# A change to a kernel

A Trainium2 kernel in Tile. Each change is traced through the code before it is run; then its result is given, and at the end why.

## The inputs

From the reference program:

~~~python
D_MODEL = 1024
BATCH = 1
SEQ = 512
DEPTH = 2
N_A_LAYERS = DEPTH // 2
N_B_LAYERS = DEPTH - N_A_LAYERS
EPS = 1e-6
NEG_INF = -1e30
GDN_QK_HEADS = 8
GDN_V_HEADS = 16
GDN_HEAD_DIM = 128
GDN_QK_DIM = GDN_QK_HEADS * GDN_HEAD_DIM
GDN_V_DIM = GDN_V_HEADS * GDN_HEAD_DIM
GDN_CONV_DIM = 2 * GDN_QK_DIM + GDN_V_DIM
GDN_IN_DIM = GDN_CONV_DIM + GDN_V_DIM + 2 * GDN_V_HEADS
GDN_CONV_WIDTH = 4
GDN_CHUNK = 64
SWA_Q_HEADS = 16
SWA_KV_HEADS = 4
SWA_GROUP = SWA_Q_HEADS // SWA_KV_HEADS
SWA_HEAD_DIM = 64
SWA_WINDOW = 128
SWA_BLOCK = 128
REL_BUCKETS = 32
REL_MAX_DISTANCE = 128
D_FF = 2816
FFN_CONV_WIDTH = 3
kernel_name = 'hybrid_gdn_swa_yoco'
_drawn_inputs = setup_inputs
def setup_inputs(seed: int = 0) -> dict:
    key = jax.random.key(seed)
    ks = jax.random.split(key, 24)
    f32 = jnp.float32
    def nrm(k, shape, scale):
        return jax.random.normal(k, shape, f32) * scale
    def gain(k, shape):
        return 1.0 + 0.02 * jax.random.normal(k, shape, f32)
    dt = jnp.exp(jax.random.uniform(ks[5], (N_A_LAYERS, GDN_V_HEADS), f32,
                                    minval=math.log(1e-3), maxval=math.log(1e-1)))
    return {
        'x': nrm(ks[0], (BATCH, SEQ, D_MODEL), 1.0),
        'a_norm_w': gain(ks[1], (N_A_LAYERS, D_MODEL)),
        'a_w_in': nrm(ks[2], (N_A_LAYERS, D_MODEL, GDN_IN_DIM), D_MODEL ** -0.5),
        'a_conv_w': nrm(ks[3], (N_A_LAYERS, GDN_CONV_WIDTH, GDN_CONV_DIM), GDN_CONV_WIDTH ** -0.5),
        'a_a_log': jnp.log(jax.random.uniform(ks[4], (N_A_LAYERS, GDN_V_HEADS), f32,
                                              minval=1.0, maxval=16.0)),
        'a_dt_bias': dt + jnp.log(-jnp.expm1(-dt)),
        'a_out_norm_w': gain(ks[6], (N_A_LAYERS, GDN_HEAD_DIM)),
        'a_w_out': nrm(ks[7], (N_A_LAYERS, GDN_V_DIM, D_MODEL), GDN_V_DIM ** -0.5),
        'kv_norm_w': gain(ks[8], (D_MODEL,)),
        'w_kv': nrm(ks[9], (D_MODEL, 2 * SWA_KV_HEADS * SWA_HEAD_DIM), D_MODEL ** -0.5),
        'b_norm_w': gain(ks[10], (N_B_LAYERS, D_MODEL)),
        'b_w_q': nrm(ks[11], (N_B_LAYERS, D_MODEL, SWA_Q_HEADS * SWA_HEAD_DIM), D_MODEL ** -0.5),
        'b_sinks': nrm(ks[12], (N_B_LAYERS, SWA_Q_HEADS), 0.5),
        'b_w_o': nrm(ks[13], (N_B_LAYERS, SWA_Q_HEADS * SWA_HEAD_DIM, D_MODEL),
                     (SWA_Q_HEADS * SWA_HEAD_DIM) ** -0.5),
        'rel_bias_table': nrm(ks[14], (REL_BUCKETS, SWA_Q_HEADS), 0.5),
        'ffn_norm_w': gain(ks[15], (DEPTH, D_MODEL)),
        'ffn_w_up': nrm(ks[16], (DEPTH, D_MODEL, 2 * D_FF), D_MODEL ** -0.5),
        'ffn_conv_w': nrm(ks[17], (DEPTH, FFN_CONV_WIDTH, 2 * D_FF), FFN_CONV_WIDTH ** -0.5),
        'ffn_conv_b': nrm(ks[18], (DEPTH, 2 * D_FF), 0.02),
        'ffn_w_down': nrm(ks[19], (DEPTH, D_FF, D_MODEL), D_FF ** -0.5),
        'final_norm_w': gain(ks[20], (D_MODEL,)),
    }
def setup_inputs(seed=0):
    import zlib
    import numpy as np
    out = dict(_drawn_inputs(seed))
    spreads = {}
    factors = {'a_out_norm_w': 4.357,
     'kv_norm_w': 8.0,
     'b_norm_w': 8.0,
     'b_sinks': 64.0,
     'ffn_norm_w': 2.879,
     'ffn_conv_b': 3.022,
     'final_norm_w': 8.722}
    for name, (base, spread) in spreads.items():
        noise = np.random.default_rng([zlib.crc32(name.encode()), seed]).standard_normal(out[name].shape)
        drawn = base * np.exp(spread * noise) if base else spread * noise
        out[name] = jnp.asarray(drawn.astype(out[name].dtype))
    for name, factor in factors.items():
        out[name] = (out[name] * factor).astype(out[name].dtype)
    return out
~~~

## The kernel

This version passes the check below. Parts that the changes do not touch are left out, as marked.

~~~python
from contextlib import ExitStack
import concourse.bass as bass
import concourse.tile as tile
from concourse import mybir
from concourse.masks import make_identity
from concourse._compat import with_exitstack
F32 = mybir.dt.float32
F32R = mybir.dt.float32r
BF16 = mybir.dt.bfloat16
AF = mybir.ActivationFunctionType
ALU = mybir.AluOpType
AX = mybir.AxisListType
PSUM = bass.MemoryType.PSUM
DRAM = bass.MemoryType.DRAM
P = 128
T = 512
NC = T // P
D = 1024
KD = D // P
EPS = 1e-6
NEG = -1e30
HQK = 8
HV = 16
DFF = 2816
NF = DFF // P
ORDER = [
# ... lines 27 to 32 left out
SHIFT = {"R": 6, "B": -28, "g": -40, "K": -1, "N": 7, "C": -2, "P": -3}
# ... lines 34 to 60 left out
):
    nc = tc.nc
    V, S, G, PE, SP = nc.vector, nc.scalar, nc.gpsimd, nc.tensor, nc.sync
    cp = ctx.enter_context(tc.tile_pool(name="const", bufs=1))
    cp.tile([P, 40], F32, name="gap_x")
    dp = ctx.enter_context(tc.tile_pool(name="scratch", bufs=1, space=DRAM))
    cnt = [0]
    def nm(s):
        cnt[0] += 1
        return f"{s}_{cnt[0]}"
    wpool = ctx.enter_context(tc.tile_pool(name="weights", bufs=1, side="right"))
    psum = ctx.enter_context(tc.tile_pool(name="ps", bufs=1, space=PSUM))
    BANKS = {"d": 3, "g": 2, "s": 2, "p": 1}
    main = ctx.enter_context(tc.tile_pool(name="main", bufs=1))
    PAIRS = {"sy": 4, "nt": 2, "kT": 2, "qT": 2, "at": 2, "ktok": 2, "vt": 2, "pz": 2, "m32": 1}
    ROWS = {
        "xh": 8,
        "xl": 8,
        "acc": 2,
        "sz": 2,
        "va": 2,
        "dt": 4,
        "ol": 1,
        "zl": 1,
# ... lines 85 to 88 left out
        "p6s": 1,
        "gr": 1,
        "f": 3,
    }
    def row(tag, dt=F32, n=T):
        return main.tile([P, n], dt, tag=tag, bufs=ROWS[tag], name=nm(tag))
    def pair(tag, dt=F32):
        return main.tile([P, 2, T], dt, tag=tag, bufs=PAIRS[tag], name=nm(tag))
    def bank(tag):
        return psum.tile([P, T], F32, tag=tag, bufs=BANKS[tag], name=nm(tag))
    def const(shape, dt=F32, s="c"):
        return cp.tile(list(shape), dt, name=nm(s))
    def load_stage(w, r0, kt, c0):
        st = wpool.tile([P, 8, 256], F32, tag="stage", bufs=2, name=nm("stage"))
        SP.dma_start(st[:, :kt, :], tiles_of(w, r0, kt, c0))
        return st
    def tiles_of(w, r0, kt, c0):
        return w[r0 : r0 + kt * P, c0 : c0 + 256].rearrange("(k p) c -> p k c", p=P)
    def cast(st, kt, half, m=P):
        hi = wpool.tile([P, 8, P], F32R, tag="whi", bufs=3, name=nm("whi"))
        lo = wpool.tile([P, 8, P], F32R, tag="wlo", bufs=3, name=nm("wlo"))
        src = st[:, :kt, half * P : half * P + m]
        S.copy(hi[:, :kt, :m], src)
        V.tensor_tensor(lo[:, :kt, :m], src, hi[:, :kt, :m].bitcast(F32), op=ALU.subtract)
        return hi, lo
    def load_rows(w, tags):
        rows = [row(t)[:].rearrange("p (k c) -> p k c", k=2) for t in tags]
        for i, r in enumerate(rows):
            SP.dma_start(r, tiles_of(w, 2 * i * P, 2, 0))
        return rows
    def cast_rows(rows, half):
        w = weights()
        for i, r in enumerate(rows):
            cast_to(w, 2 * i, r[:, :, half * P : half * P + P])
        return w
    def weights():
        return [wpool.tile([P, 8, P], F32R, tag=t, bufs=3, name=nm(t)) for t in ("whi", "wlo")]
    def cast_to(w, at, src):
        n = src.shape[1]
        hi, lo = [t[:, at : at + n, :] for t in w]
        S.copy(hi, src)
        V.tensor_tensor(lo, src, hi.bitcast(F32), op=ALU.subtract)
    def mm3(ps, w, kt, xh, xl, first=True, last=True, m=P):
        hi, lo = w
        done = []
        for k in range(kt):
            PE.matmul(ps, hi[:, k, :m], xh[k], start=first and k == 0, stop=False)
            PE.matmul(ps, hi[:, k, :m], xl[k][:], start=False, stop=False)
            done.append(PE.matmul(ps, lo[:, k, :m], xh[k], start=False, stop=last and k == kt - 1))
        return done
    def split(src, hi, lo):
        S.copy(hi[:], src)
        V.tensor_tensor(lo[:], src, hi[:].bitcast(F32), op=ALU.subtract)
    def split_scaled(src, col, hi, lo):
        S.activation(hi[:], src, AF.Identity, scale=col)
        V.scalar_tensor_tensor(lo[:], src, col, hi[:].bitcast(F32), op0=ALU.mult, op1=ALU.subtract)
    def behind(later, earlier):
        info = mybir.DependencyInfo(mybir.DependencyClass.NoSync, mybir.DependencyReason.DATA)
        tc.add_manual_dep(later.ins, earlier.ins.name, info, reason="order of issue")
    def together(makes, *after):
        first = None
        for make in makes:
            if first is None:
                first = make()
                for a in after:
                    behind(first, a)
            else:
                with tc.high_priority(JUMP):
                    behind(make(), first)
    JUMP = 4000000
    def turn_row(ps, src, *after):
        cut = [slice(c * P, (c + 1) * P) for c in range(NC)]
        together([lambda cs=cs: PE.transpose(ps[:, cs], src[:, cs], ident[:]) for cs in cut], *after)
    xs = []
    for c in range(NC):
        xt = main.tile([P, D], F32, tag="sy", bufs=4, name=nm("xt"))
        SP.dma_start(xt[:], x[0, c * P : (c + 1) * P, :])
        xs.append(xt)
    win = a_w_in[0]
    first = wpool.tile([P, 8, 256], F32, tag="stage", bufs=2, name=nm("stage"))
    for i in range(2):
        cs = slice(HQK * P + i * P, HQK * P + (i + 1) * P)
        SP.dma_start(first[:, :, i * P : (i + 1) * P], win[:, cs].rearrange("(k p) c -> p k c", p=P))
    held_stage = {HQK * P: first}
    ident = const([P, P], s="ident")
    make_identity(nc, ident[:])
    identr = const([P, P], F32R, s="identr")
    S.copy(identr[:], ident[:])
    ones = const([P, P], s="ones")
    V.memset(ones[:], 1.0)
    epsc = const([P, 1], s="eps")
    V.memset(epsc[:], EPS)
    onec = ones[:, 0:1]
    warm = const([P, 1], s="warm")
    S.activation(warm[:], epsc[:], AF.Sqrt)
    def columns(parts, n, s, q=SP, tag="acc", place="g"):
        st = row(tag, n=P)
        r = 0
        for ap in parts:
            k = ap.shape[0]
            q.dma_start(st[r : r + k, :], ap)
            r += k
        ps = bank(place)
        PE.transpose(ps[:, :n], st[:n, :], ident[:n, :n])
        t = const([P, n], s=s)
        V.tensor_copy(t[:], ps[:, :n])
        return t
# ... lines 196 to 207 left out
    NA, NFFN, NKV, NB, CB = 0, 8, 24, 32, 40
    for c in range(NC):
        junk = main.tile([P, D], F32, tag="nt", bufs=2, name=nm("junk"))
        r = const([P, 1], s="rx")
        S.activation(junk[:], xs[c], AF.Square, accum_out=r[:])
        S.activation(r[:], r[:], AF.Sqrt, bias=epsc[:, 0:1], scale=1.0 / D)
        V.reciprocal(r[:], r[:])
        V.tensor_scalar(xs[c][:], xs[c][:], r[:, 0:1], None, op0=ALU.mult)
    xh, xl = [], []
    for k in range(KD):
        ps = bank("g") if k % 2 else bank("s")
        for c in range(NC):
            PE.transpose(ps[:, c * P : (c + 1) * P], xs[c][:, k * P : (k + 1) * P], ident[:])
        h, l = row("xh", F32R), row("xl", F32R)
        split_scaled(ps[:], norm_c[:, NA + k : NA + k + 1], h, l)
# ... lines 223 to 225 left out
    def conv_silu(ps, t, o):
        acc = row("acc")
        S.activation(acc[:], ps[:], AF.Identity, scale=cw_c[:, 96 + t : 97 + t])
        for d in range(1, 4):
            col = cw_c[:, 32 * (3 - d) + t : 32 * (3 - d) + t + 1]
            V.scalar_tensor_tensor(acc[:, d:], ps[:, : T - d], col, acc[:, d:], op0=ALU.mult, op1=ALU.add)
        S.activation(o, acc[:], AF.Silu)
        return o
    st = [{} for _ in range(4)]
    passes = {}
    def project(c0, i):
        if c0 not in held_stage:
            held_stage[c0] = load_stage(win, 0, 8, c0)
        ps = bank("d")
        passes[c0 + P * i] = mm3(ps[:], cast(held_stage[c0], 8, i), KD, xh, xl)
        return ps
    def key_proj(g, i):
        if i == 0:
            st[g]["k"] = pair("kT")
        conv_silu(project(HQK * P + 256 * g, i), 8 + 2 * g + i, st[g]["k"][:, i, :])
    key_proj(0, 0)
    wpool.tile([P, 120], F32, tag="gap", bufs=1, name="gap_w")
    QKV = 2 * HQK * P + HV * P
    gst = wpool.tile([P, 8, 256], F32, tag="stage", bufs=2, name=nm("gst"))
# ... lines 250 to 252 left out
    S.dma_start(gst[:, :, 32:48], win[:, c_b + 16 : c_b + 32].rearrange("(k p) c -> p k c", p=P))
    gw = cast(gst, KD, 0, m=48)
    gps = bank("d")
    mm3(gps[:48, :], gw, KD, xh, xl, m=48)
    gp16 = const([48, 2], s="gp16")
    SP.dma_start(gp16[32:48, 0:1], a_a_log.rearrange("a h -> h a"))
    SP.dma_start(gp16[32:48, 1:2], a_dt_bias.rearrange("a h -> h a"))
    nega = const([48, 1], s="nega")
    S.activation(nega[32:48, :], gp16[32:48, 0:1], AF.Exp)
    V.tensor_scalar(nega[32:48, :], nega[32:48, :], -1.0, None, op0=ALU.mult)
    R = row("sz")
    G.memset(R[0:80, :], 0.0)
    dtb = gp16[32:48, 1:2]
    sp_a = row("va")
    S.activation(R[0:16, :], gps[0:16, :], AF.Sigmoid)
    S.activation(sp_a[32:48, :], gps[32:48, :], AF.Abs, bias=dtb)
    S.activation(sp_a[32:48, :], sp_a[32:48, :], AF.Exp, scale=-1.0)
    S.activation(sp_a[32:48, :], sp_a[32:48, :], AF.Ln, bias=ones[32:48, 0:1])
    sp_r = row("va")
    S.activation(sp_r[32:48, :], gps[32:48, :], AF.Relu, bias=dtb)
    V.tensor_tensor(sp_a[32:48, :], sp_a[32:48, :], sp_r[32:48, :], op=ALU.add)
    V.tensor_scalar(sp_r[32:48, :], sp_a[32:48, :], nega[32:48, 0:1], None, op0=ALU.mult)
    for c in range(NC):
        cs = slice(c * P, (c + 1) * P)
        V.tensor_tensor_scan(R[32:48, cs], ones[32:48, 0:P], sp_r[32:48, cs], 0.0, op0=ALU.mult, op1=ALU.add)
    for c in range(NC):
        cs = slice(c * P, (c + 1) * P)
        V.tensor_scalar(
            R[64:80, cs], R[32:48, cs], -1.0, R[32:48, c * P + P - 1 : c * P + P], op0=ALU.mult, op1=ALU.add
        )
    gr = row("gr", F32R)[:, :]
    G.memset(gr.bitcast(F32), 0.0)
    S.copy(gr[0:16, :], R[32:48, :])
    ghi2 = row("sz", F32R)
    S.copy(ghi2[32:48, :], R[32:48, :])
    V.tensor_tensor(gr[32:48, :], R[32:48, :], ghi2[32:48, :].bitcast(F32), op=ALU.subtract)
    sk = const([P, 16], s="sk")
    G.memset(sk[:], 0.0)
    G.affine_select(sk[:], sk[:], pattern=[[-1, 16]], compare_op=ALU.not_equal, fill=1.0, base=0, channel_multiplier=1)
    G.affine_select(sk[:], sk[:], pattern=[[-1, 16]], compare_op=ALU.not_equal, fill=1.0, base=-32, channel_multiplier=1)
    skr = const([P, 16], F32R, s="skr")
    S.copy(skr[:], sk[:])
    mneg = row("acc", n=P)
    G.memset(mneg[:], 0.0)
    G.affine_select(
        mneg[:],
        mneg[:],
        pattern=[[1, P]],
        compare_op=ALU.is_ge,
        fill=-(2.0**100),
        base=0,
        channel_multiplier=-1,
    )
    mnegr = const([P, P], F32R, s="mnegr")
    S.copy(mnegr[:], mneg[:])
    gtp = bank("g")
    turned_gates = [
        PE.transpose(gtp[:, c * 80 : c * 80 + 80], R[0:80, c * P : (c + 1) * P], ident[0:80, 0:80])
        for c in range(NC)
    ]
    gt = const([P, NC, 80], s="gt")
    S.copy(gt[:], gtp[:, 0 : NC * 80].rearrange("p (c r) -> p c r", c=NC))
    def hc(ap):
        return ap.rearrange("p c h -> p h c")
    beta_t, gc_t, gd_t = hc(gt[:, :, 0:16]), hc(gt[:, :, 32:48]), hc(gt[:, :, 64:80])
    ngc = const([P, 16, NC], s="ngc")
    V.tensor_scalar(ngc[:], gc_t, -1.0, None, op0=ALU.mult)
    egc = const([P, 16, NC], s="egc")
    S.activation(egc[:], gc_t, AF.Exp)
    negegc = const([P, 16, NC], s="negegc")
    V.tensor_scalar(negegc[:], egc[:], -1.0, None, op0=ALU.mult)
    egd = const([P, 16, NC], s="egd")
    S.activation(egd[:], gd_t, AF.Exp)
    gl16 = const([P, 16, NC], s="gl16")
    V.tensor_tensor(gl16[:], gc_t, gd_t, op=ALU.add)
    egl = const([P, 16, NC], s="egl")
    S.activation(egl[:], gl16[:], AF.Exp)
    Xg = main.tile([P, 4, T], F32, tag="Xg", bufs=1, name="Xg")
    G.memset(Xg[:], 0.0)
    pz = [pair("pz")[:, 0, 0:256] for _ in range(2)]
    tmp6 = row("p6s")
    sso = const([P, 16, NC], s="sso")
    f_c = const([P, 16, NC], s="fc")
    sse = const([P, 2, 8, NC], s="sse")
    nk = const([P, 8, NC], s="nk")
    rk2 = const([P, 8, NC], s="rk2")
    brk = const([P, 16, NC], s="brk")
    kap = const([P, 16, NC], s="kap")
    nd = dp.tile([4, 4, NC, 4, 32, 32], F32, name="nd")
    td = dp.tile([4, 4, NC, 4, 32, 32], F32, name="td")
    od = dp.tile([4, P, NC, T], F32, name="od")
    zd = dp.tile([HV, P, T], F32, name="zd")
    yd = dp.tile([HV, P, T], F32, name="yd")
# ... lines 346 to 358 left out
    def key_norms(g):
        pr = slice(2 * g, 2 * g + 2)
        st[g]["kk"] = pair("m32")
        for i in range(2):
            kT = st[g]["k"][:, i, :]
            ps = bank("g")
            cut = [slice(c * P, (c + 1) * P) for c in range(NC)]
            together([lambda cs=cs: PE.matmul(ps[:, cs], kT[:, cs], kT[:, cs], start=True, stop=True) for cs in cut])
            S.copy(st[g]["kk"][:, i, :], ps[:])
            diag = row("va")
            d3 = diag[:].rearrange("p (c t) -> p c t", c=NC)
            V.tensor_tensor(
                d3,
                ps[:].rearrange("p (c t) -> p c t", c=NC),
                ident[:].unsqueeze(1).to_broadcast([P, NC, P]),
                op=ALU.mult,
            )
            V.tensor_reduce(sse[:, 0, 2 * g + i, :], d3, axis=AX.X, op=ALU.add)
        V.tensor_scalar(sse[:, 0, pr, :], sse[:, 0, pr, :], EPS, None, op0=ALU.add)
        V.reciprocal(rk2[:, pr, :], sse[:, 0, pr, :])
        S.activation(nk[:, pr, :], sse[:, 0, pr, :], AF.Sqrt)
        for i in range(2):
            hs = slice(4 * g + 2 * i, 4 * g + 2 * i + 2)
            V.tensor_tensor(
                brk[:, hs, :],
                beta_t[:, hs, :],
                rk2[:, 2 * g + i : 2 * g + i + 1, :].to_broadcast([P, 2, NC]),
                op=ALU.mult,
            )
            V.tensor_tensor(kap[:, hs, :], brk[:, hs, :], egd[:, hs, :], op=ALU.mult)
    def key_products(g, i):
        st[g]["nt", i] = pair("nt")
        for j in range(2):
            hh = 2 * i + j
            h = 4 * g + hh
            ps = bank("g")
            PE.matmul(ps[:], skr[:, h : h + 1].to_broadcast([P, P]), gr, start=True, stop=False)
            PE.matmul(
                ps[:].rearrange("p (c t) -> p c t", c=NC),
                identr[:],
                mnegr[:].unsqueeze(1).to_broadcast([P, NC, P]),
                start=False,
                stop=True,
            )
            dt = row("dt")
            for c in range(NC):
                cs = slice(c * P, (c + 1) * P)
                S.activation(dt[:, cs], ps[:, cs], AF.Exp, bias=ngc[:, h, c : c + 1])
            d3 = dt[:].rearrange("p (c t) -> p c t", c=NC)
            V.tensor_tensor(d3, d3, brk[:, h, :].unsqueeze(2).to_broadcast([P, NC, P]), op=ALU.mult)
            nt = st[g]["nt", i][:, j, :]
            V.tensor_tensor(nt, st[g]["kk"][:, i, :], dt[:], op=ALU.mult)
            for b in range(4):
                bs = slice(32 * b, 32 * b + 32)
                SP.dma_start(
                    nd[g, hh, :, b, :, :].rearrange("n s c -> s n c"),
                    nt[bs, :].rearrange("p (n c) -> p n c", n=NC)[:, :, bs],
                )
            st[g]["dt", hh] = dt
    def query_proj(g, i):
        if i == 0:
            st[g]["q"] = pair("qT")
        conv_silu(project(256 * g, i), 2 * g + i, st[g]["q"][:, i, :])
    def query_norms(g):
        for i in range(2):
            ps = bank("g")
            junk = row("va")
            turn_row(ps, st[g]["q"][:, i, :])
            for c in range(NC):
                cs = slice(c * P, (c + 1) * P)
                S.activation(junk[:, cs], ps[:, cs], AF.Square, accum_out=sse[:, 1, 2 * g + i, c : c + 1])
        pr = slice(2 * g, 2 * g + 2)
        V.tensor_scalar(sse[:, 1, pr, :], sse[:, 1, pr, :], EPS, None, op0=ALU.add)
    def query_products(g, i):
        pq = bank("g")
        k, q = st[g]["k"][:, i, :], st[g]["q"][:, i, :]
        cut = [slice(c * P, (c + 1) * P) for c in range(NC)]
        together([lambda cs=cs: PE.matmul(pq[:, cs], k[:, cs], q[:, cs], start=True, stop=True) for cs in cut])
        at = pair("at")
        for j in range(2):
            V.tensor_tensor(at[:, j, :], pq[:], st[g]["dt", 2 * i + j][:], op=ALU.mult)
            st[g]["at", 2 * i + j] = at[:, j, :]
    def key_tokens(g, i):
        ps = bank("g")
        turn_row(ps, st[g]["k"][:, i, :])
        kt = pair("ktok")
        for j in range(2):
            V.tensor_tensor(
                kt[:, j, :].rearrange("p (c t) -> p c t", c=NC),
                ps[:].rearrange("p (c t) -> p c t", c=NC),
                kap[:, 4 * g + 2 * i + j, :].unsqueeze(2).to_broadcast([P, NC, P]),
                op=ALU.mult,
            )
            st[g]["kt", 2 * i + j] = kt[:, j, :]
    def value_proj(g, hh):
        i, j = hh // 2, hh % 2
        v = row("va")
        conv_silu(project(2 * HQK * P + 512 * g + 256 * i, j), 16 + 4 * g + hh, v[:])
        if j == 0:
            st[g]["vt", i] = pair("vt")
        ps = bank("g")
        turn_row(ps, v)
        vt = st[g]["vt", i][:, j, :]
        for c in range(NC):
            cs = slice(c * P, (c + 1) * P)
            S.activation(vt[:, cs], ps[:, cs], AF.Copy, scale=nk[:, 2 * g + i, c : c + 1])
        st[g]["v", hh] = vt
    def solve(g, part):
        if part == 0:
            N = main.tile([64, 32, 32], F32, tag="sy", bufs=4, name=nm("sN"))
            Tm = main.tile([64, 32, 32], F32, tag="sy", bufs=4, name=nm("sT"))
# ... lines 470 to 474 left out
        N, Tm = st[g]["N"], st[g]["T"]
        for s in range(8 * part, min(8 * part + 8, 31)):
            n, m = 31 - s, s + 1
            tv = tmp6[0:64, : n * m].rearrange("p (a b) -> p a b", a=n)
            V.tensor_tensor(
                tv,
                N[:, s, s + 1 : 32].unsqueeze(2).to_broadcast([64, n, m]),
                Tm[:, s : s + 1, 0:m].to_broadcast([64, n, m]),
                op=ALU.mult,
            )
# ... lines 485 to 494 left out
    def levels(g, pr):
        Yt = pair("sy")
        X = Xg[:, 2 * pr : 2 * pr + 2, :]
# ... lines 498 to 503 left out
        for c in range(8):
            ks = slice(32 * c, 32 * c + 32)
            PE.matmul(p1[32:64, ks], n4[0:32, c, 32:64], x4[0:32, c, 0:32], start=True, stop=True)
            PE.matmul(p1[96:128, ks], n4[64:96, c, 96:128], x4[64:96, c, 64:96], start=True, stop=True)
        S.copy(z[32:64, :], p1[32:64, 0:256])
        S.copy(z[96:128, :], p1[96:128, 0:256])
        p3 = bank("s")
        for c in range(8):
            ks = slice(32 * c, 32 * c + 32)
            PE.matmul(p3[32:64, ks], y4[32:64, c, 32:64], z[32:64, ks], start=True, stop=True)
            PE.matmul(p3[64:96, ks], z[96:128, ks], y4[96:128, c, 96:128], start=True, stop=True)
            PE.matmul(p3[0:32, ks], z[32:64, ks], y4[32:64, c, 32:64], start=True, stop=True)
        blocks = lambda ps, r: ps[r : r + 32, 0:256].rearrange("p (n j) -> p n j", n=8)
        V.tensor_scalar(x4[32:64, :, 0:32], blocks(p3, 32), -1.0, None, op0=ALU.mult)
        V.tensor_scalar(y4[0:32, :, 32:64], blocks(p3, 0), -1.0, None, op0=ALU.mult)
        V.tensor_scalar(y4[64:96, :, 96:128], blocks(p3, 64), -1.0, None, op0=ALU.mult)
        half = lambda c: slice(64, 128) if c % 2 == 0 else slice(0, 64)
        other = lambda c: half(c + 1)
        w64 = lambda c: slice(64 * (c // 2), 64 * (c // 2) + 64)
        p6 = bank("p")
        for c in range(8):
            PE.matmul(p6[half(c), w64(c)], n4[0:64, c, 64:128], x4[0:64, c, 0:64], start=True, stop=True)
        p6s = tmp6
        for c in range(2):
            S.copy(p6s[64:128, 256 * c : 256 * c + 256], p6[half(c), 0:256])
        p7 = bank("s")
        for c in range(8):
            k = 256 * (c % 2) + 64 * (c // 2)
            PE.matmul(p7[other(c), w64(c)], p6s[64:128, k : k + 64], y4[64:128, c, 64:128], start=True, stop=True)
        for c in range(2):
            yb = y4[0:64, c : 8 : 2, 64:128]
# ... lines 535 to 539 left out
    def scan(g, c):
        w = st[g]
        S0 = w.get("S")
        cs = slice(c * P, (c + 1) * P)
        hj = [(h, slice(h * P, (h + 1) * P)) for h in range(4)]
        last = []
# ... lines 546 to 616 left out
    def gate_proj(h):
        ps = project(QKV + 256 * (h // 2), h % 2)
        sz = row("sz")
        S.activation(sz[:], ps[:], AF.Silu)
        SP.dma_start(zd[h], sz[:])
# ... lines 622 to 639 left out
    rb = dp.tile([16, 384], F32, name="rb")
    sink = const([P, 16], s="sink")
    nsink = const([P, 16], s="nsink")
    def bias_rows():
        SP.dma_start(sink[:], b_sinks[0:1, :].to_broadcast([P, 16]))
        V.tensor_scalar(nsink[:], sink[:], -1.0, None, op0=ALU.mult)
        oh_t = row("gr")
        SP.dma_start(oh_t[0:32, 0:P], onehot)
        SP.dma_start(oh_t[0:32, P : P + 16], rel_bias_table)
        rp = bank("g")
        PE.matmul(rp[0:16, 0:P], oh_t[0:32, P : P + 16], oh_t[0:32, 0:P], start=True, stop=True)
        rv = row("zl")
        V.memset(rv[0:16, 0:384], NEG)
        V.tensor_copy(rv[0:16, P - 1 : 2 * P - 1], rp[0:16, 0:P])
        SP.dma_start(rb[:], rv[0:16, 0:384])
    JOBS = {
# ... lines 656 to 669 left out
    base = tc.cur_priority
# ... lines 671 to 687 left out
    ROLES = {
# ... lines 689 to 702 left out
    YROLE = ["kT", "qT", "nt", "nt", "sy", "sy", "kT", "qT", "sy", "sy", "at", "at", "ktok", "ktok", "vt", "vt"]
    turn = {}
    def nxt(role, tags):
        turn[role] = turn.get(role, -1) + 1
        return tags[turn[role] % len(tags)]
    def r2(role, dt=F32):
        return row(nxt(role, ROLES[role]), dt)
    def wide(role):
        return pair(nxt("wide", YROLE), F32R)
    def third_stage():
        return main.tile([P, 6, 256], F32, tag="st3", bufs=1, name=nm("st3"))
# ... lines 714 to 725 left out
    h4 = main.tile([P, 4, T], F32, tag="Xg", bufs=1, name="h4")
# ... lines 727 to 733 left out
    xrows += [row("f")[:] for _ in range(2)]
    for m in range(KD):
        x3 = xrows[m].rearrange("p (c e) -> p c e", c=NC)
        SP.dma_start(x3, x[0, :, m * P : (m + 1) * P].rearrange("(c p) e -> p c e", p=P))
        pt = bank("g")
        turn_row(pt, xrows[m])
        S.copy(hT[m], pt[:])
    for m2 in range(KD // 2):
        sts = [load_stage(a_w_out[0], 1024 * u, 8, 256 * m2) for u in range(2)]
        for j in range(2):
            m = 2 * m2 + j
            ps = bank("d")
            for u in range(2):
# ... lines 747 to 749 left out
    def rstd_cols(h):
        acc = None
        for k in range(KD):
            sq = r2("sum" if acc is None else "hsq")
            S.activation(sq[:], h[k], AF.Square)
            if acc is None:
                acc = sq
            else:
                V.tensor_tensor(acc[:], acc[:], sq[:], op=ALU.add)
        ps = bank("g")
        for c in range(NC):
            PE.matmul(ps[:, c : c + 1], acc[:, c * P : (c + 1) * P], onec, start=True, stop=True)
        rt = const([P, NC], s="rt")
        S.activation(rt[:], ps[:, 0:NC], AF.Sqrt, bias=epsc[:, 0:1], scale=1.0 / D)
        V.reciprocal(rt[:], rt[:])
        return rt
    def rstd_rows(h):
        rt = rstd_cols(h)
        dg = third_stage()[:, 0:2, :].rearrange("p k c -> p (k c)")
        V.tensor_tensor(
            dg[:].rearrange("p (c t) -> p c t", c=NC),
            ident[:].unsqueeze(1).to_broadcast([P, NC, P]),
            rt[:].unsqueeze(2).to_broadcast([P, NC, P]),
            op=ALU.mult,
        )
        ps = bank("g")
        PE.matmul(ps[:], ones[:], dg[:], start=True, stop=True)
        r = r2("rstd")
        S.copy(r[:], ps[:])
        return r
    def normed(h, off):
        xh, xl = [], []
        for k in range(KD):
            a, b = r2("xh", F32R), r2("xl", F32R)
            split_scaled(h[k], norm_c[:, off + k : off + k + 1], a, b)
            xh.append(a)
            xl.append(b)
        return xh, xl
    def ffn(l, h, last=False):
# ... lines 789 to 791 left out
        def tap(j, t):
            i = j * 2 * NF + t
            return fcw[l][:, i : i + 1] if i < 128 else onw_c[:, 4 * l + i - 128 : 4 * l + i - 127]
        def up(w, t, tag):
            ps = bank("d")
            mm3(ps[:], w, KD, uh, ul)
            u = r2("u")
            V.tensor_tensor(u[:], ps[:], rs[:], op=ALU.mult)
            acc = r2(tag)
            b = CB + 2 * NF * l + t
            S.activation(acc[:], u[:], AF.Identity, bias=norm_c[:, b : b + 1], scale=tap(2, t))
            for d in (1, 2):
                V.scalar_tensor_tensor(
                    acc[:, d:], u[:, : T - d], tap(2 - d, t), acc[:, d:], op0=ALU.mult, op1=ALU.add
                )
            return acc
        for t0, t1 in ((0, 12), (12, NF)):
            plain = last and t1 == NF
# ... lines 810 to 815 left out
                sv = load_stage(wup, 0, 8, DFF + t * P)
                f = []
                for j in range(2):
                    a = up(cast(sg, 8, j), t + j, "ga")
                    S.activation(a[:], a[:], AF.Silu)
                    b = up(cast(sv, 8, j), NF + t + j, "va")
                    V.tensor_tensor(b[:], a[:], b[:], op=ALU.mult)
                    f.append(b)
                sevens.append(forms(*f, rows, plain))
            n = len(sevens)
            parts = (range(0, 3), range(3, n))
            todo = []
            for m2 in range(KD // 2):
                srcs = [tiles_of(wdn, (t0 + 2 * r[0]) * P, 2 * len(r), 256 * m2) for r in parts]
                sts = [down_stage(src) for src in srcs]
                if not (plain and m2 == KD // 2 - 1):
                    todo.append(seven_products(sts, srcs, parts, sevens, h_pairs[m2], m2 % 2))
                    if m2 == 1:
                        advance(todo, "0 1 0")
                    elif m2 > 1:
                        advance(todo, f"{m2 - 2} {m2 - 1} {m2} ")
                    if m2 == KD // 2 - 1:
                        advance(todo, f"{m2 - 1} {m2} {m2}")
                    continue
                advance(todo, f"{m2 - 2} {m2 - 1} {m2 - 1}")
                xs2 = [x for f in sevens for x in (f["f0"], f["f1"])]
                def last_mm(ps, ws, ts, u):
                    r = parts[u]
                    for i, k in enumerate(range(2 * r[0], 2 * r[-1] + 2)):
                        (hi, lo), (xhi, xlo) = ws[u], xs2[k]
                        PE.matmul(ps, hi[:, i, :], xhi[:, ts], start=k == 0, stop=False)
                        PE.matmul(ps, hi[:, i, :], xlo[:, ts], start=False, stop=False)
                        PE.matmul(ps, lo[:, i, :], xhi[:, ts], start=False, stop=k == 2 * n - 1)
                ws = [cast(sts[u], 2 * len(parts[u]), 0) for u in range(2)]
                ps = bank("d")
                for u in range(2):
                    last_mm(ps[:], ws, slice(0, T), u)
                V.tensor_tensor(h[KD - 2], h[KD - 2], ps[:], op=ALU.add)
                ws = [cast(sts[u], 2 * len(parts[u]), 1) for u in range(2)]
                final(h, lambda ps, ts, u: last_mm(ps, ws, ts, u))
    HALF = [slice(0, 256), slice(256, 512)]
    def form_rows():
        for _ in range(len(YROLE)):
            w = wide("G")
            yield w[:, 0, :]
            yield w[:, 1, :]
        for tag in ("S", "S", "us", "f", "f", "f", "gr"):
            yield row(tag, F32R)[:]
        w = pair("m32", F32R)
        yield w[:, 0, :]
        yield w[:, 1, :]
        yield row("acc", F32R)[:]
    def forms(f0, f1, rows, plain):
        B11, B12, B21, B22 = f0[:, HALF[0]], f0[:, HALF[1]], f1[:, HALF[0]], f1[:, HALF[1]]
# ... lines 870 to 873 left out
        V.tensor_tensor(tb[:, HALF[1]], B21, ta[:, HALF[1]], op=ALU.subtract)
        def parts(src, hi, lo):
            S.copy(hi, src)
            V.tensor_tensor(lo, src, hi.bitcast(F32), op=ALU.subtract)
            return hi, lo
        def halves(names, w):
            return {n: [t[:, HALF[i]] for t in w] for i, n in enumerate(names)}
        w1 = parts(f1[:], next(rows), next(rows))
        out = {"f1": w1, **halves(("B21", "B22"), w1)}
        if plain:
            out["f0"] = parts(f0[:], next(rows), next(rows))
            out.update(halves(("B11",), out["f0"]))
        else:
            r = next(rows)
            out["B11"] = parts(B11, r[:, HALF[0]], r[:, HALF[1]])
        out.update(halves(("T1", "T2"), parts(ta[:], next(rows), next(rows))))
        out.update(halves(("T3", "T4"), parts(tb[:], next(rows), next(rows))))
        return out
    def advance(todo, order):
        for i in order.split():
            next(todo[int(i)])
    turns = [0]
    def down_stage(src):
        kt = src.shape[1]
        turns[0] += 1
        if turns[0] % 3 == 0:
            st = third_stage()
        else:
            st = wpool.tile([P, 8, 256], F32, tag="stage", bufs=2, name=nm("stage"))
        SP.dma_start(st[:, :kt, :], src)
        return st
    def seven_products(sts, srcs, parts, sevens, hp, odd):
        h11, h12, h21, h22 = [hp[:, i, HALF[u]] for i in range(2) for u in range(2)]
        n = len(sevens)
        def blocks(u):
            e, o = slice(0, 2 * len(parts[u]), 2), slice(1, 2 * len(parts[u]), 2)
            return sts[u][:, e, 0:P], sts[u][:, o, 0:P], sts[u][:, e, P : 2 * P], sts[u][:, o, P : 2 * P]
        def product(ps, w, at, form, u, first=True, step=2):
            for i, k in enumerate(parts[u]):
                hi, lo = sevens[k][form]
                wk = at + step * i
                kw = dict(skip_group_check=not first)
                PE.matmul(ps, w[0][:, wk, :], hi, start=first and k == 0, stop=False, **kw)
                PE.matmul(ps, w[0][:, wk, :], lo, start=False, stop=False, **kw)
                PE.matmul(ps, w[1][:, wk, :], hi, start=False, stop=k == n - 1, **kw)
        def add(dst, ps):
            V.tensor_tensor(dst, dst, ps, op=ALU.add)
        a, b, d, c = [bank(t)[:, 0:256] for t in ("d", "g", "s", "d" if odd else "p")]
        for u in range(2):
            A11, A12, A21, A22 = blocks(u)
            nk, end = len(parts[u]), u == 1
            V.tensor_tensor(A21, A21, A22, op=ALU.add)
            w = cast(sts[u], 2 * nk, 0)
            product(a, w, 0, "B11", u)
            if end:
                add(h11, a)
            product(b, w, 1, "B21", u)
            if end:
                add(h11, b)
            V.tensor_tensor(A11, A21, A11, op=ALU.subtract)
            V.tensor_tensor(A12, A12, A11, op=ALU.subtract)
            w = cast(sts[u], 2 * nk, 1)
            product(d, w, 0, "T1", u)
            if end:
                add(h22, d)
            product(c, w, 1, "T4", u)
            if end:
                add(h21, c)
            V.tensor_tensor(A22, A22, A11, op=ALU.subtract)
            yield
        e = bank("g")[:, 0:256]
        w4 = weights()
        for u in range(2):
            w = cast(sts[u], 2 * len(parts[u]), 0)
            product(a, w, 0, "T2", u, first=False)
            product(d, w, 1, "B22", u, first=False)
            cast_to(w4, 4 * u, blocks(u)[3])
        add(hp.rearrange("p u (v t) -> p (u v) t", v=2)[:, 1:4, :], a.unsqueeze(1).to_broadcast([P, 3, 256]))
        add(h12, d)
        for u in range(2):
            product(e, w4, 4 * u, "T3", u, step=1)
        add(hp[:, 1, :].rearrange("p (u t) -> p u t", u=2), e.unsqueeze(1).to_broadcast([P, 2, 256]))
        yield
    def final(h, last_down):
        hw, acc = [], None
        for k in range(KD):
            t = r2("xh")
            hw.append(t)
            if k == KD - 1:
                break
            V.tensor_scalar(t[:], h[k], onw_c[:, 9 + k : 10 + k], None, op0=ALU.mult)
            sq = r2("sum" if acc is None else "hsq")
            S.activation(sq[:], h[k], AF.Square)
            if acc is None:
                acc = sq
            else:
                V.tensor_tensor(acc[:], acc[:], sq[:], op=ALU.add)
        def turned(hf, c, tag):
            pt = bank(tag)
            for k in range(4):
                PE.transpose(pt[:, k * P : (k + 1) * P], hw[4 * hf + k][:, c * P : (c + 1) * P], ident[:])
            return pt
        CUTS = [(0, 2), (2, 4)]
        parts = [bank("d") for _ in CUTS]
        S.activation(warm[:], acc[:, 0:1], AF.Sqrt)
        front = [turned(0, c, t) for c, t in enumerate(["s", "s", "p", "g"])]
        h7, w7 = h[KD - 1], hw[KD - 1]
        sq7 = r2("hsq")
        rt = const([P, NC], s="rt")
        ts = [slice(a * P, b * P) for a, b in CUTS]
        def finish(u):
            c0, c1 = CUTS[u]
            cs = slice(c0, c1)
            V.tensor_scalar(w7[:, ts[u]], h7[:, ts[u]], onw_c[:, 16:17], None, op0=ALU.mult)
            S.activation(sq7[:, ts[u]], h7[:, ts[u]], AF.Square)
            back = [turned(1, c, "s" if u and c % 2 else "d") for c in range(c0, c1)]
            ps = bank("g")
            for c in range(c0, c1):
                for x in (acc, sq7):
                    PE.matmul(ps[:, c : c + 1], x[:, c * P : (c + 1) * P], onec, start=x is acc, stop=x is sq7)
            S.activation(rt[:, cs], ps[:, cs], AF.Sqrt, bias=epsc[:, 0:1], scale=1.0 / D)
            V.reciprocal(rt[:, cs], rt[:, cs])
            for c in range(c0, c1):
                for hf, pt in enumerate((front[c], back[c - c0])):
                    y = r2("xl")
                    if hf:
                        S.activation(y[:], pt[:], AF.Copy, scale=rt[:, c : c + 1])
                    else:
                        V.tensor_scalar(y[:], pt[:], rt[:, c : c + 1], None, op0=ALU.mult)
                    SP.dma_start(out[0, c * P : (c + 1) * P, hf * T : (hf + 1) * T], y[:])
        n = len(CUTS)
# ... lines 1005 to 1012 left out
    Vp = main.tile([P, NC, 256], F32, tag="m32", bufs=1, name="Vp")
    def attention(h):
# ... lines 1015 to 1018 left out
        for kv in range(2):
# ... lines 1020 to 1022 left out
            for i in range(2):
                ps = bank("d")
                mm3(ps[:], cast(st, 8, i) if kv else cast_rows(key_weights, i), KD, kxh, kxl)
                products.append(ps)
            if kv == 0:
                rs = rstd_rows(h)
            for i, ps in enumerate(products):
                f = r2("va")
                V.tensor_tensor(f[:], ps[:], rs[:], op=ALU.mult)
                if kv == 0:
                    near, far = keys[i]
                    split(f[:], near[:, 0, :], near[:, 1, :])
                    for a, b in ((slice(0, 64), slice(64, 128)), (slice(64, 128), slice(0, 64))):
                        SP.dma_start(far[a, :, :].bitcast(F32), near[b, :, :].bitcast(F32))
                else:
                    pt = bank("g")
                    for c in range(NC):
                        cs = slice(c * P, (c + 1) * P)
                        turned_values.append(PE.transpose(pt[:, cs], f[:, cs], ident[:]))
                    S.copy(Vp[:, :, i * P : (i + 1) * P], pt[:].rearrange("p (c e) -> p c e", c=NC))
        qxh, qxl = normed(h, NB)
        S.activation(warm[:], rs[:, 0:1], AF.Exp, scale=0.0)
        stq = {}
        bias, queries, heads = {}, {}, {}
        ah, al = [], []
        issued = []
        def one_by_one(ps, w, k, xh, xl, first, last):
            hi, lo = w
            issued.append(PE.matmul(ps, hi[:, k, :], xh, start=first, stop=False))
            yield
            PE.matmul(ps, hi[:, k, :], xl, start=False, stop=False)
            yield
            PE.matmul(ps, lo[:, k, :], xh, start=False, stop=last)
            yield
# ... lines 1057 to 1073 left out
        def scores(u):
# ... lines 1075 to 1078 left out
            sm = cp.tile([P, 12], F32, tag="sm", bufs=4, name=nm("sm"))
# ... lines 1080 to 1118 left out
        def turn_back(u):
            for i in range(2):
                e, kb0, W = heads[u, i]
                pt = bank("g")
                for b in range(2 * W // P):
                    PE.transpose(pt[:, b * P : (b + 1) * P], e[:, b * P : (b + 1) * P], ident[:])
                pT = r2("pT")
                S.copy(pT[:, 0 : 2 * W], pt[:, 0 : 2 * W])
                heads[u, i] = (pT, kb0, W)
# ... lines 1128 to 1153 left out
        def out_tile(m, sts={}):
            if m % 2 == 0:
                sts[m // 2] = load_stage(b_w_o[0], 0, 8, 128 * m)
            return bank("d"), cast(sts[m // 2], 8, m % 2)
        begun = 5
        def early_outputs(opened):
            for m in range(3):
                opened.append(out_tile(m))
                ps, w = opened[m]
                for k in range(begun):
                    yield from one_by_one(ps[:], w, k, ah[k], al[k], k == 0, False)
        def late_outputs(opened, ks):
            for k in ks:
                for ps, w in opened:
                    yield from one_by_one(ps[:], w, k, ah[k], al[k], False, False)
        at, opened = [], []
        def dense():
            for p in range(2, 8):
                yield from query(p)
            yield from early_outputs(opened)
        def take(stream, n):
            for _ in range(n):
                next(stream, None)
# ... lines 1177 to 1214 left out
_INS = [
# ... lines 1216 to 1237 left out
_OUTS = [((1, T, D), "float32")]
_STARTS = list(range(16)) + [16, 19, 21, 24, 27, 31, 35, 40, 46, 52, 59, 67, 77, 87, 99, 113, 128]
def kernel(**inputs):
# ... lines 1241 to 1251 left out
    for name in _INS + ["onehot"]:
        a = onehot if name == "onehot" else _np.ascontiguousarray(inputs[name])
        arrays[f"in_{name}_dram"] = a
        args.append(nc.dram_tensor(f"in_{name}_dram", a.shape, _mybir.dt.from_np(a.dtype), kind="ExternalInput").ap())
    for i, (shape, dtype) in enumerate(_OUTS):
        dt = _mybir.dt.from_np(_np.dtype(dtype))
        args.append(nc.dram_tensor(f"out_{i}_dram", shape, dt, kind="ExternalOutput").ap())
# ... lines 1259 to 1263 left out
~~~

## The check

Each version is built for the chip and then run in the instruction-level simulator with its race detector on. The run must end, and the outputs must be finite and agree with the reference within bounds. A version can fail by a data race, a semaphore race, a deadlock, NaN or inf, wrong values, a read of memory that it has not written, or a refusal by the build. The simulator fills memory that was never written with NaN and refuses most reads of bytes that still belong to an earlier tile. Tile gives a tile its slot at its first write; tiles of one tag take their slots in the order in which the code first writes them, while other ready work may be reordered; a deadlock over slots is found when the kernel is built.

## Change 1, to the kernel above

~~~diff
--- before.py
+++ after.py
@@ -172,8 +172,6 @@
     held_stage = {HQK * P: first}
     ident = const([P, P], s="ident")
     make_identity(nc, ident[:])
-    identr = const([P, P], F32R, s="identr")
-    S.copy(identr[:], ident[:])
     ones = const([P, P], s="ones")
     V.memset(ones[:], 1.0)
     epsc = const([P, 1], s="eps")
@@ -292,19 +290,6 @@
     G.affine_select(sk[:], sk[:], pattern=[[-1, 16]], compare_op=ALU.not_equal, fill=1.0, base=-32, channel_multiplier=1)
     skr = const([P, 16], F32R, s="skr")
     S.copy(skr[:], sk[:])
-    mneg = row("acc", n=P)
-    G.memset(mneg[:], 0.0)
-    G.affine_select(
-        mneg[:],
-        mneg[:],
-        pattern=[[1, P]],
-        compare_op=ALU.is_ge,
-        fill=-(2.0**100),
-        base=0,
-        channel_multiplier=-1,
-    )
-    mnegr = const([P, P], F32R, s="mnegr")
-    S.copy(mnegr[:], mneg[:])
     gtp = bank("g")
     turned_gates = [
         PE.transpose(gtp[:, c * 80 : c * 80 + 80], R[0:80, c * P : (c + 1) * P], ident[0:80, 0:80])
@@ -392,20 +377,15 @@
             hh = 2 * i + j
             h = 4 * g + hh
             ps = bank("g")
-            PE.matmul(ps[:], skr[:, h : h + 1].to_broadcast([P, P]), gr, start=True, stop=False)
-            PE.matmul(
-                ps[:].rearrange("p (c t) -> p c t", c=NC),
-                identr[:],
-                mnegr[:].unsqueeze(1).to_broadcast([P, NC, P]),
-                start=False,
-                stop=True,
-            )
+            PE.matmul(ps[:], skr[:, h : h + 1].to_broadcast([P, P]), gr, start=True, stop=True)
             dt = row("dt")
             for c in range(NC):
                 cs = slice(c * P, (c + 1) * P)
                 S.activation(dt[:, cs], ps[:, cs], AF.Exp, bias=ngc[:, h, c : c + 1])
             d3 = dt[:].rearrange("p (c t) -> p c t", c=NC)
-            V.tensor_tensor(d3, d3, brk[:, h, :].unsqueeze(2).to_broadcast([P, NC, P]), op=ALU.mult)
+            V.scalar_tensor_tensor(
+                d3, d3, 1.0, brk[:, h, :].unsqueeze(2).to_broadcast([P, NC, P]), op0=ALU.min, op1=ALU.mult
+            )
             nt = st[g]["nt", i][:, j, :]
             V.tensor_tensor(nt, st[g]["kk"][:, i, :], dt[:], op=ALU.mult)
             for b in range(4):
@@ -437,6 +417,10 @@
         at = pair("at")
         for j in range(2):
             V.tensor_tensor(at[:, j, :], pq[:], st[g]["dt", 2 * i + j][:], op=ALU.mult)
+            a3 = at[:, j, :].rearrange("p (c t) -> p c t", c=NC)
+            G.affine_select(
+                a3, a3, pattern=[[0, NC], [1, P]], compare_op=ALU.is_ge, fill=0.0, base=0, channel_multiplier=-1
+            )
             st[g]["at", 2 * i + j] = at[:, j, :]
     def key_tokens(g, i):
         ps = bank("g")
@@ -831,13 +815,12 @@
                 if not (plain and m2 == KD // 2 - 1):
                     todo.append(seven_products(sts, srcs, parts, sevens, h_pairs[m2], m2 % 2))
                     if m2 == 1:
-                        advance(todo, "0 1 0")
+                        for i in (0, 1, 0, 0, 1, 1):
+                            next(todo[i])
                     elif m2 > 1:
-                        advance(todo, f"{m2 - 2} {m2 - 1} {m2} ")
-                    if m2 == KD // 2 - 1:
-                        advance(todo, f"{m2 - 1} {m2} {m2}")
+                        for _ in range(3):
+                            next(todo[m2])
                     continue
-                advance(todo, f"{m2 - 2} {m2 - 1} {m2 - 1}")
                 xs2 = [x for f in sevens for x in (f["f0"], f["f1"])]
                 def last_mm(ps, ws, ts, u):
                     r = parts[u]
@@ -889,9 +872,6 @@
         out.update(halves(("T1", "T2"), parts(ta[:], next(rows), next(rows))))
         out.update(halves(("T3", "T4"), parts(tb[:], next(rows), next(rows))))
         return out
-    def advance(todo, order):
-        for i in order.split():
-            next(todo[int(i)])
     turns = [0]
     def down_stage(src):
         kt = src.shape[1]
@@ -941,7 +921,7 @@
                 add(h21, c)
             V.tensor_tensor(A22, A22, A11, op=ALU.subtract)
             yield
-        e = bank("g")[:, 0:256]
+        e = bank("p" if odd else "g")[:, 0:256]
         w4 = weights()
         for u in range(2):
             w = cast(sts[u], 2 * len(parts[u]), 0)
~~~

### Trace

1. The diff, hunk by hunk.
 - (a) `identr`, a const [128,128] F32R, and its `S.copy` are removed.
 - (b) `mneg` (one tile of tag "acc") and const `mnegr` are removed, with the GpSimd memset, the select and the copy.
 - (c) In `key_products` the mask matmul is removed and the gate matmul becomes `start=True, stop=True`. The multiply becomes `scalar_tensor_tensor` with min 1.0, then mult by `brk`.
 - (d) In `query_products` a GpSimd `affine_select` runs in place on each `at[:, j, :]`.
 - (e) The order of `next` on the `seven_products` generators changes.
 - (f) `advance` is removed.
 - (g) `e` takes tag "p" on odd `m2` and "g" on even.

2. Names. The printed uses of `identr` and `mnegr` are those in `key_products`, and both go. Each `advance` call in the printed lines is replaced or removed. The left-out stretches cannot be searched, so no fault is drawn from them.

3. Gate matmul. Does the group still open and close correctly? `skr[:, h]` holds 1 at rows h and h+32. `gr` holds the high part of the cumulative gate in rows 0:16, the low part in 32:48, and zero elsewhere. One matmul of 512 fp32 columns fills one bank. With `start=True` it overwrites its region, so ps[s,t] = gc[t] on all 128 partitions. Nothing accumulates afterwards. Closed by the flags.

4. Exponent without a mask. `S.activation(dt[:, cs], ps[:, cs], AF.Exp, bias=ngc[...])` gives exp(gc[t]-gc[s]). The gate steps are negative, so for t>=s the value is at most 1 up to rounding. For t<s the exponent is positive. Size: the rate reaches 16 and softplus has a mean near 0.15 when dt is near 0.1, so a strong head can lose about 2.4 per token, or near 300 over 128 tokens. At s=127, t=0, exp can exceed fp32 range and give +inf. The previous mask gave exp(-2^100)=0 there. Is that inf carried on?

5. The next operation on those bytes is `op0=ALU.min` with 1.0, then `op1=ALU.mult` by `brk`. min(+inf, 1) is 1 and 1*brk is finite, so the order avoids inf*0. NaN would need a NaN argument, but ps and `ngc` are both finite. The inf lives only in `dt` between the ScalarE write and the VectorE read. The stated condition is that outputs be finite. Whether a transient inf is itself reported cannot be settled from the code, so this stays a residual risk.

6. For t>=s, min changes only rounding above 1, at the diagonal. Operands: `d3` is SBUF [128,4,128], the scalar is an immediate, and the second tensor is a zero-step broadcast of [128,4] to [128,4,128]. Both inputs start at partition 0, so the Trainium skill's VectorE warning about two SBUF inputs in different quadrants does not apply.

7. `nt` is now nonzero for t<s. Who reads that half? The DMAs copy the 32x32 diagonal blocks to `nd`. In `solve`, s=0 reads `N[:, 0, 1:32]`, s=15 reads `N[:, 15, 16:32]`, and s=30 reads `N[:, 30, 31:32]`: strictly column > row each time. In `levels`, the reads are `n4[0:32, c, 32:64]`, `n4[64:96, c, 96:128]` and `n4[0:64, c, 64:128]`, all above the diagonal. The garbage half is never picked up in printed lines. Parts of `solve`, `levels` and `scan` are left out.

8. `at` also inherits the garbage half, because `pq*dt` has it. The added select uses pattern `[[0, NC],[1, P]]` with channel multiplier -1, so its value is t-s. At c=0, s=0 all t are kept. At s=64, t=63 gives -1 and is filled with 0.0. At c=3, s=127 only t=127 stays. That is the same half as the old mask, diagonal included. `st[g]["at", ...]` is stored after the select in program order.

9. Is the select legal and ordered? `at` is SBUF F32, so GpSimd touches no PSUM. VectorE write, GpSimd read-write and the later reader share a tracked tile, so each cross-engine edge gets a wait. On GpSimd each element of the select stays in its partition, hence on its own core; within the select no core reads what another core wrote.

10. Removed tiles. `mneg` was one allocation of "acc" (2 slots). Without it the later "acc" tiles have one tile fewer ahead of them, each still waiting if both slots are held. The waits that go are those of the mask copies and matmul, whose data is gone as well. SBUF use only shrinks.

11. Generators. Each `seven_products` yields after u=0, after u=1 and at the end: three `next` calls. `m2=1` runs 0,1,0,0,1,1, so 0 and 1 each get three. `m2=2` gives three to 2. `m2=3` in the non-plain case gives three to 3. In the plain case `m2=3` appends nothing, 2 is already finished, and the removed `advance` only completed 1 and 2. No product is lost and no StopIteration arises.

12. PSUM slots. 0a takes d, g, s, p. 1a takes d, g, s, d: now d is 3 of 3, g 2 of 2, s 2 of 2, p 1 of 1. 0b ends b0 and c0 through `add(h11, b)` and `add(h21, c)`. 0c wants "g" for e0, and b0 has been read out. 1b ends b1 and c1. 1c wants "p" for e1, and c0 was released in 0b. 2a wants "p" for c2, released by the last add of 1c; a2, b2 and d2 find banks freed by 0c or 1b. 3c wants "p" after c2 was read in 2b. Does any wait point forward? None does.

13. Stage slots over the first half. Turns 1,2 are "stage", 3 is "st3", 4,5 "stage", 6 "st3", 7,8 "stage". Turn 4 needs turn 1 released, which is after 0c. 0a, 1a (turn 3), 0b and 0c all run without turn 4, and 1b then uses it. Turn 5 needs 0c, turn 6 needs 1c, turn 7 needs 1c, and turn 8 needs 2c before 3b.

14. The other phases. Turns 9..16 start with st3: turn 12 needs turn 9, freed by 0c before 1b; turn 14 needs turn 11, freed by 1c. Turns 17..24: turn 20 needs turn 17, freed by 0c before 1b; turn 21 needs turn 18. Turns 25..32 repeat the first phase. No cycle.

15. Weight tiles. The third part holds `w4` plus at most two `w`: three of "whi" and "wlo". From 1c on, the third parts no longer interleave with others' first parts.

16. Accumulation across parts. `a` and `d` reopen with `first=False`, no start flag, after their first adds. The Trainium skill's PSUM page says a matmul without `first_mm` adds where the bit is set. Each tile owns its bank, so no other start clears those bits between. `e` on "p" starts with its own k=0 flag.

17. Weighing. Races, slots, flags, mask direction and generator counts close on quoted lines. The riskiest access is the ScalarE Exp that may write +inf for t<s, closed for values by `op0=ALU.min` ahead of `op1=ALU.mult`. If a transient inf were reported, the failure would be E. The forecast is that the version should pass.

Verdict before the run: it passes the check (chance of passing: 77 in 100).

### Result

The version produced NaN or inf.

~~~text
NonfiniteError: dt.float32@g_112_477_set+128:[[512, 128], [1, 128]]_acted has 554 nonfinite elements, 3.38134765625%
~~~

## Trying a fix

Steps 4 and 5 found it: `g_112` is the `bank("g")` tile read by Exp, `+128` the chunk at c=1, and 554 of 128*128 elements, 3.38134765625%, are nonfinite once `_acted`. `ALU.min` comes too late, so the exponent must be capped before Exp.

~~~diff
--- before.py
+++ after.py
@@ -382,5 +382,6 @@
             for c in range(NC):
                 cs = slice(c * P, (c + 1) * P)
-                S.activation(dt[:, cs], ps[:, cs], AF.Exp, bias=ngc[:, h, c : c + 1])
+                V.tensor_scalar(dt[:, cs], ps[:, cs], ngc[:, h, c : c + 1], 0.0, op0=ALU.add, op1=ALU.min)
+                S.activation(dt[:, cs], dt[:, cs], AF.Exp)
             d3 = dt[:].rearrange("p (c t) -> p c t", c=NC)
             V.scalar_tensor_tensor(
~~~

The exponent `gc[t] - gc[s]` is now at most 0 when Exp reads it, so no result exceeds about 1, while the t>=s half keeps its values up to rounding. No tile is added. `dt` is now first written by VectorE, which changes the schedule slightly. The remaining risks are a slot deadlock from that, or a fault hidden behind the first, in the reordered `seven_products` or in left-out lines of `scan` that read the unmasked half. Both look small. Chance of passing: 85 in 100.

The patched version passed the check.

The run confirms that capping the exponent at 0 before Exp ends the failure; the patched version was not run on a chip. The patch removes the overflow itself. Because min with 1.0 would have turned each overflow into 1 anyway, `dt` after that min should be the same as before the patch up to rounding. So the patch likely changes no output on a chip. It gives up no part of the change and adds four VectorE instructions per head. `op0=ALU.min` with 1.0 now catches only rounding above 1. No other printed Exp needs the cap.

## Why change 1 failed

The deciding rule comes from the first run's message: the result of an activation (`_acted`) is tested for finite values, before a later `op0=ALU.min` can read it. Before the change, the `mnegr` matmul put -(2.0**100) on every t<s, so Exp gave 0 there.

On a chip, by the code, min would turn +inf or any large value into 1 before the multiply, so likely only the checker objects (not run). The Trainium skill's ScalarE page sends a +Inf input of exp to +Inf.

The trace in hindsight. Step 5 went wrong. Step 4 had the overflow on the right line, with a correct order of size. Step 5 then said "The stated condition is that outputs be finite" and left a transient inf as a residual risk. The check's own list of failures names "NaN or inf" without limiting it to the outputs, so an inf in `dt` had to be counted as a likely failure. Step 4's "near 300" against a limit of about 88.7 made the inf itself very likely from the print. Step 17 repeats the error: `op0=ALU.min` closes the value only, not the write by ScalarE that comes before it.

Steps 7, 11 and 12 hold on recount: the strict upper reads in `solve`, three `next` calls per generator, and the slot order over tags "d", "g", "s" and "p". The patched version keeps the new generator order, the unmasked `nt` and the `affine_select` on `at`, and it passed.

To carry over. When an additive mask ahead of an Exp is replaced by a clamp or select after it, check how large the Exp's argument can become over the part formerly masked, and bound it before the Exp where it can pass the fp32 limit. Under a checker that tests an activation's result, a later min does not excuse an inf.
